# A change to a kernel

A Trainium2 kernel in raw Bass. Each change is traced through the code before it is run; then its result is given, and at the end why.

## The inputs

From the reference program:

~~~python
D_MODEL = 1024
BATCH = 1
SEQ = 512
DEPTH = 2
N_A = DEPTH // 2
N_B = DEPTH - N_A
HEAD_DIM = 64
MEM_LEN = 256
N_MEM_HEADS = 4
MEM_WIDTH = N_MEM_HEADS * HEAD_DIM
MIX_WIDTH = D_MODEL - MEM_WIDTH
CONV_CH = MIX_WIDTH
CONV_WIDTH = 31
N_FOX_HEADS = MIX_WIDTH // HEAD_DIM
D_FF = 2816
FFN_CONV_WIDTH = 3
BLOCK_Q = 128
RMS_EPS = 1e-6
LN_EPS = 1e-5
GRID_W = 64
CHUNK = 128
Q_BLOCK = 128
D_A = D_MODEL // 2
H_A = 8
HD_A = D_A // H_A
D_B = D_MODEL // 2
H_B = D_B // HEAD_DIM
KV_HEADS = 2
Q_PER_KV = H_B // KV_HEADS
D_KV = KV_HEADS * HEAD_DIM
ROPE_AXIS_DIM = HEAD_DIM // 2
ROPE_THETA = 10000.0
EPS = 1e-6
SPLITS = (D_A, D_A, D_A, D_B, D_KV, D_KV, D_B)
D_IN = sum(SPLITS)
D_MIX = D_A + D_B
_drawn_inputs = setup_inputs
def setup_inputs(seed=0):
    out = dict(first_inputs(seed))
    for name, value in second_inputs(seed + 1).items():
        if name != "x":
            out[name + "_2"] = value
    return out
def setup_inputs(seed=0):
    import zlib
    import numpy as np
    out = dict(_drawn_inputs(seed))
    spreads = {}
    factors = {'ln_b': 2.724, 'g_mem': 6.029, 'ln_a_b_2': 3.948, 'q_norm_g_2': 8.0, 'k_norm_g_2': 8.0}
    for name, (base, spread) in spreads.items():
        noise = np.random.default_rng([zlib.crc32(name.encode()), seed]).standard_normal(out[name].shape)
        drawn = base * np.exp(spread * noise) if base else spread * noise
        out[name] = __import__('jax').numpy.asarray(drawn.astype(out[name].dtype))
    for name, factor in factors.items():
        out[name] = (out[name] * factor).astype(out[name].dtype)
    return out
~~~

## The kernel

This version passes the check below. Parts that the changes do not touch are left out, as marked.

~~~python
from contextlib import ExitStack
import concourse.bass as bass
from concourse import mybir
P = 128
T = 512
TM = 256
D = 1024
KT = D // P
HD = 64
MIX = 768
MT = MIX // P
CW = 31
# ... lines 13 to 15 left out
DFF = 2816
FT = DFF // P
QT = T // P
UNIT = KT * P
SLOTS = 4
# ... lines 21 to 35 left out
U_MEM = U_QM0 + 2
U_OUT0 = U_MEM + 8
# ... lines 38 to 48 left out
def accs_before(u):
    n = u
    for first in (U_DN0, U_DN1):
        inside = min(max(u - first, 0), DOWN_UNITS)
        n -= inside - inside // DOWN_PER_TILE
    return n
# ... lines 55 to 79 left out
def two_blocks(nc, wstream, xT, memT, params, consts, rope, wsT, sbT, out):
# ... lines 81 to 85 left out
    MUL, ADD, SUB = ALU.mult, ALU.add, ALU.subtract
    ctx = ExitStack()
    with ctx:
# ... lines 89 to 100 left out
        xs_hi = put("xs_hi", [P, KT, T], f32r)
        xs_lo = put("xs_lo", [P, KT, T], f32r)
# ... lines 103 to 114 left out
        rstd_ln = put("rstd_ln", [P, T], f32, fs_at + (T + 8) * 4)
        rstd = put("rstd", [P, T], f32)
# ... lines 117 to 154 left out
        conv = take("conv", [P, MT, T])
        qm0 = take("qm0", [P, 2, T])
        mem_kv0 = take("mem_kv0", [P, 4, TM])
        vm0 = take("vm0", [P, 2, TM])
        pt0 = [take(f"pt0_{i}", [P, 2, T]) for i in range(2)]
# ... lines 160 to 192 left out
        bank = [ctx.enter_context(nc.psum_tensor(f"bank{i}", [P, T], f32)) for i in range(8)]
        acc = bank[0:2]
        b_stat, b_cast = bank[2], bank[3]
        b_s = [bank[0], bank[1], bank[4], bank[5]]
# ... lines 197 to 199 left out
        def sem(name):
            return ctx.enter_context(nc.semaphore(name))
# ... lines 202 to 206 left out
        unit_in = [sem(f"unit_in{s}") for s in range(SLOTS)]
        unit_hi = sem("unit_hi")
        unit_lo = sem("unit_lo")
        unit_used = sem("unit_used")
        acc_free = sem("acc_free")
        consts_b = sem("consts_b")
        split_hi = sem("split_hi")
        split_lo = sem("split_lo")
# ... lines 215 to 233 left out
        s_norm = sem("s_norm")
# ... lines 235 to 254 left out
        h_lo = sem("h_lo")
# ... lines 256 to 280 left out
            attentions.append(a)
            return a
        def half(h):
            return slice(HD * (h % 2), HD * (h % 2) + HD)
        def mem_attention(name, qm, kv, vm, pt, read):
            return attention(
                name, N_MEM, False,
                lambda h, qt: qm[half(h), h // 2, qt * P:(qt + 1) * P],
# ... lines 289 to 295 stand in the diff
            lambda h, nk: kf[half(h), h // 2, 0:nk],
            lambda h, kt: vf[:, kt, h * HD:(h + 1) * HD], pt1, T, fl[3], 0,
            lambda p: (split_lo, KT * SP_YF + p + 1))
        att_m1 = mem_attention("m1", qm1, mem_kv1, vm1, pt1, lambda p: (split_lo, KT * SP_YF + MT + p + 1))
        att_g = [attention(
            f"gqa{l}", N_GQA, False,
            lambda h, qt: qk[half(h), h // 2, qt * P:(qt + 1) * P],
            lambda h, nk: qk[half(h), 4, 0:nk],
# ... lines 304 to 307 left out
        NORMS = [("x", KT, D, RMS_EPS), ("mem", KT, D, RMS_EPS), ("ln", MT, MIX, LN_EPS), ("f0", KT, D, RMS_EPS),
                 ("b", KT, D, RMS_EPS), ("f1", KT, D, RMS_EPS), ("fin", KT, D, RMS_EPS)]
        for l in range(2):
            NORMS += [(f"pre{l}", KT, D, EPS_2), (f"ln{l}", AT, DA, EPS_2), (f"post{l}", KT, D, EPS_2)]
# ... lines 312 to 316 left out
        STATS = ["x", "mem", "ln", "f0", "b", "f1", "fin", "pre0", "qk0", "ln0", "post0", "pre1", "qk1", "ln1", "post1"]
# ... lines 318 to 327 left out
        def _(sp):
# ... lines 329 to 337 left out
            with sp.Fori(1, groups) as g:
                for s in range(SLOTS):
                    sp.wait_ge(unit_lo, g * SLOTS + s - SLOTS + 1)
                    sp.dma_start(raw[s][:], wstream[g * SLOTS + s]).then_inc(unit_in[s], 16)
            for u in range(groups * SLOTS, UNITS):
                sp.wait_ge(unit_lo, u - SLOTS + 1)
                sp.dma_start(raw[u % SLOTS][:], wstream[u]).then_inc(unit_in[u % SLOTS], 16)
# ... lines 345 to 349 left out
        def _(pool):
            def low(s, u):
                pool.wait_ge(unit_hi, u + 1)
                nc.gpsimd.tensor_tensor(w_lo[s][:].rearrange("p k c -> p (k c)"), raw[s][:],
                                        w_hi[s][:].rearrange("p k c -> p (k c)").bitcast(f32),
                                        SUB).then_inc(unit_lo, 1)
            def scale_probs(a):
                for i in range(a.n):
# ... lines 358 to 360 left out
                    nc.gpsimd.tensor_scalar(prob[b % 3][:, 0:nk], prob[b % 3][:, 0:nk], rinv[:, b % 4:b % 4 + 1],
                                            1.0, MUL, MUL).then_inc(at_p, 1)
# ... lines 363 to 382 left out
        def _(act):
            A = nc.scalar.activation
            own = Tally(act_did, act)
            def high(u, g=0):
                s = u % SLOTS
                if u >= SLOTS:
                    act.wait_ge(unit_used, g * SLOTS + (u - SLOTS + 1))
                act.wait_ge(unit_in[s], g * 16 + (u // SLOTS + 1) * 16)
# ... lines 391 to 395 left out
            def split(no, gain, source, ready=None):
                for k in range(KT):
# ... lines 398 to 400 left out
                    A(xs_hi[:, k, :], source(k), ACT.Copy, **kw).then_inc(split_hi, 1)
# ... lines 402 to 406 left out
            def residual(first, name):
                for m in range(KT):
                    high_for(first + m)
                    act.wait_ge(acc_free, accs_before(first + m) + 1)
                    square(name, m, x[:, m, :])
            def attend(a, hook):
                pairs = a.heads // 2
                for i in range(a.n + 6):
                    if i < a.n:
                        nk = keys_of(a, i % QT)
                        b = a.i0 + i
                        act.wait_ge(at_max, b + 1)
                        if b >= 3:
                            act.wait_ge(at_t, b - 2)
                        A(prob[b % 3][:, 0:nk], b_s[b % 4][:, 0:nk], ACT.Exp, bias=nmax[:, b % 4:b % 4 + 1],
                          accum_out=rsum[:, b % 4:b % 4 + 1]).then_inc(at_exp, 1)
                    if i >= 13 and (i - 13) % 8 == 0 and (i - 13) // 8 < pairs:
                        hook((i - 13) // 8)
            def out_high(a):
                def hook(p):
                    act.wait_ge(at_o, 2 * (a.p0 + p) + 2)
                    A(xs_hi[:, a.tile0 + p, :], b_o[(a.p0 + p) % 2][:], ACT.Copy).then_inc(split_hi, 1)
                return hook
            def values_down(no, dst, src_bank):
                act.wait_ge(vt_up, no + 1)
                A(dst, src_bank, ACT.Copy).then_inc(vt_down, 1)
            def ffn(l, up, dn, name):
# ... lines 434 to 436 left out
                with act.Fori(0, FT // 2) as g:
                    for j in range(2):
# ... lines 439 to 443 left out
                        for e, (src, dst) in enumerate(((u_g, t_g), (u_v, t_v))):
                            act.wait_ge(acc_free, g * 4 + (acc0 + 2 * j + e + 1))
                            if e == 0:
                                act.wait_ge(h_lo, n + (l + 1))
# ... lines 448 to 454 left out
                for m in range(KT):
                    for c in range(DOWN_PER_TILE):
                        high_for(dn + m * DOWN_PER_TILE + c)
                    act.wait_ge(acc_free, accs_before(dn) + m + 1)
# ... lines 459 to 466 left out
            for k in range(KT):
                act.wait_ge(x_normed, k + 1)
                A(xs_hi[:, k, :], x_norm[k % 2][:], ACT.Copy).then_inc(split_hi, 1)
# ... lines 470 to 472 left out
            def conv_share(t):
                act.wait_ge(conv_up, t + 1)
                A(conv[:, t, :], b_s[2 + t % 2][:], ACT.Identity, bias=col("b_dw_a", t)).then_inc(conv_down, 1)
            for t in range(MT):
                high_for(2 * t)
                act.wait_ge(unit_used, 2 * t + 1)
                A(glu[:, t, CW - 1:], acc[0][:], ACT.Identity, bias=col("b_glu", t)).then_inc(acc_free, 1)
# ... lines 480 to 485 left out
                act.wait_ge(unit_used, 2 * t + 2)
                if t >= 2:
                    act.wait_ge(glu_ok, t - 1)
                A(gate[t % 2][:], acc[1][:], ACT.Sigmoid, bias=col("b_glu", MT + t)).then_inc(acc_free, 1)
# ... lines 490 to 498 left out
            for j in range(2):
                high_for(U_QM0 + j)
                act.wait_ge(unit_used, U_QM0 + j + 1)
                A(qm0[:, j, :], acc[j % 2][:], ACT.Copy, scale=HD ** -0.5).then_inc(acc_free, 1)
                if j == 0:
                    conv_share(MT - 1)
            for j in range(8):
                high_for(U_MEM + j)
                act.wait_ge(unit_used, U_MEM + j + 1)
                dst = mem_kv0 if j < 4 else mem_kv1
                A(dst[:, j % 4, :], acc[j % 2][:, 0:TM], ACT.Copy).then_inc(acc_free, 1)
                if j == 4:
                    for t in range(MT):
                        act.wait_ge(s_cent, t + 1)
                        square("ln", t, conv[:, t, :])
# ... lines 514 to 524 stand in the diff
            split(SP_KV, "g_kv", lambda k: x[:, k, :])
            for j in range(2 * MT + 1):
                high_for(U_KVF + j)
                if MT <= j - 1 < 2 * MT:
                    t = j - 1 - MT
                    values_down(VT_F + t, vf[:, :, t * P:(t + 1) * P],
                                b_vt[t % 2][:].rearrange("p (q c) -> p q c", c=P))
            act.wait_ge(unit_used, U_Q)
            split(SP_Q, "g_mix1", lambda k: x[:, k, :])
            F = slice(0, N_FOX)
            act.wait_ge(acc_free, accs_before(U_Q))
# ... lines 536 to 545 left out
            attend(att_f, out_high(att_f))
            attend(att_m1, out_high(att_m1))
# ... lines 548 to 550 left out
            for l in range(2):
                u0 = U_IN2 + l * L2_UNITS
                a0 = accs_before(u0)
                for k in range(KT):
# ... lines 555 to 560 left out
                    A(xs_hi[:, k, :], x[:, k, :], ACT.Copy, scale=col(f"pre_g{l}", k)).then_inc(split_hi, 1)
                    square(f"pre{l}", k, x[:, k, :])
                for j in range(IN2_UNITS):
                    high_for(u0 + j)
                    act.wait_ge(acc_free, a0 + j + 1)
# ... lines 566 to 571 left out
                    if j == 11:
                        for t in range(AT):
                            act.wait_ge(s_cent, MT + AT * l + t + 1)
                            square(f"ln{l}", t, va[:, t, :])
                    if j == 15:
                        for t in range(AT):
                            act.wait_ge(s_norm, MT + AT * l + t + 1)
# ... lines 579 to 588 left out
                for t in range(AT):
                    act.wait_ge(ya_ok, AT * l + t + 1)
                    if t == 0:
                        act.wait_ge(unit_used, u0 + IN2_UNITS)
                    A(xs_hi[:, t, :], ua[:, t, :], ACT.Copy).then_inc(split_hi, 1)
                def gated_high(p):
                    act.wait_ge(yb_ok, AT * l + p + 1)
                    A(xs_hi[:, AT + p, :], gb[:, p, :], ACT.Copy).then_inc(split_hi, 1)
                attend(att_g[l], gated_high)
                for m in range(KT):
                    high_for(u0 + IN2_UNITS + m)
                    act.wait_ge(acc_free, a0 + IN2_UNITS + m + 1)
                    square(f"post{l}", m, o_sb(m))
        @block.vector
        def _(dve):
            V = nc.vector
            own = Tally(dve_did, dve)
# ... lines 606 to 613 stand in the diff
                    V.tensor_tensor(dst, src[0:p, 0:width], by[0:p, 0:width], MUL).then_inc(acc_free, 1)
                else:
                    V.scalar_tensor_tensor(out=dst, in0=src[0:p, 0:width], scalar=factor, in1=by[0:p, 0:width],
                                           op0=MUL, op1=MUL).then_inc(acc_free, 1)
            def split(no, gain, source, ready=None):
                for k in range(KT):
                    dve.wait_ge(split_hi, KT * no + k + 1)
                    kw = 1.0 if gain is None else col(gain, k)
                    V.scalar_tensor_tensor(out=xs_lo[:, k, :], in0=source(k), scalar=kw,
                                           in1=xs_hi[:, k, :].bitcast(f32), op0=MUL, op1=SUB).then_inc(split_lo, 1)
            def add_square(name, k, first_waits=True):
                base = norm_at[name][1]
                dve.wait_ge(squared, base + k + 1)
                src = sq[(base + k) % 2][:]
                if k == 0:
                    V.tensor_copy(sq_sum[:], src).then_inc(sq_added, 1)
                else:
                    dve.wait_ge(sq_added, base + k)
                    V.tensor_tensor(sq_sum[:], sq_sum[:], src, ADD).then_inc(sq_added, 1)
            def invert(name):
# ... lines 634 to 645 left out
                own.link(V.tensor_scalar(m, b_stat[:, 0:w], 1.0 / channels, eps, MUL, ADD))
                own.link(V.tensor_scalar(t.bitcast(i32), m.bitcast(i32), 1, None, ALU.arith_shift_right))
                own.link(V.tensor_scalar(r.bitcast(i32), t.bitcast(i32), -1.0, ROOT_BITS, MUL, ADD))
                for step in range(3):
                    own.link(V.scalar_tensor_tensor(out=t, in0=r, scalar=-0.5, in1=r, op0=MUL, op1=MUL))
# ... lines 651 to 655 left out
            def spread(name, dst, width=T):
                dve.wait_ge(cast_up, cast_no[name] + 1)
                V.tensor_copy(dst[:, 0:width], b_cast[:, 0:width]).then_inc(cast_down, 1)
                dve.wait_ge(cast_down, cast_no[name] + 1)
            def residual(first, name):
                for m in range(KT):
                    u = first + m
                    src = take_acc(u, accs_before(u))
                    V.tensor_tensor(x[:, m, :], x[:, m, :], src[:], ADD).then_inc(acc_free, 1)
                    add_square(name, m)
            def attend(a, hook):
                pairs = a.heads // 2
                for i in range(a.n + 6):
                    if i < a.n:
                        nk = keys_of(a, i % QT)
                        b = a.i0 + i
                        dve.wait_ge(at_s, b + 1)
                        if b >= 4:
                            dve.wait_ge(at_exp, b - 3)
                        V.tensor_reduce(nmax[:, b % 4:b % 4 + 1], b_s[b % 4][:, 0:nk], AX.X, ALU.max,
                                        negate=True).then_inc(at_max, 1)
                    if 1 <= i <= a.n:
                        b = a.i0 + i - 1
                        dve.wait_ge(at_exp, b + 1)
                        if b >= 4:
                            dve.wait_ge(at_p, b - 3)
                        V.reciprocal(rinv[:, b % 4:b % 4 + 1], rsum[:, b % 4:b % 4 + 1]).then_inc(at_inv, 1)
                    if 2 <= i <= a.n + 1:
                        j = i - 2
                        h, qt = j // QT, j % QT
                        nt = keys_of(a, qt) // P
                        b = a.i0 + j
                        dve.wait_ge(at_t, b + 1)
                        if qt == 0 and h >= 2:
                            dve.wait_ge(at_o, 2 * a.p0 + h - 1)
                        V.tensor_copy(a.pt[h % 2][:, 0:nt, qt * P:(qt + 1) * P],
                                      b_t[b % 2][:, 0:nt * P].rearrange("p (k q) -> p k q", q=P)).then_inc(at_pt, 1)
                    if i >= 13 and (i - 13) % 8 == 0 and (i - 13) // 8 < pairs:
                        hook((i - 13) // 8)
# ... lines 695 to 701 stand in the diff
            def ffn(l, up, dn, name):
                acc0 = accs_before(up)
                pairs0 = l * FT
                w0 = PARAMS[f"w_dw_f{l}"]
                own.link(V.memset(u_g[:, 0:2], 0.0))
                V.memset(u_v[:, 0:2], 0.0).then_inc(h_lo, 1)
                dve.wait_ge(h_lo, pairs0 + l + 1)
                with dve.Fori(0, FT // 2) as g:
                    for j in range(2):
                        pair = g * 2 + j
                        n = g * 2 + (pairs0 + j)
                        for e, dst in enumerate((u_g, u_v)):
                            dve.wait_ge(unit_used, g * 4 + (up + 2 * j + e + 1))
                            V.tensor_tensor(dst[:, 2:T + 2], acc[(acc0 + e) % 2][:], rstd[:], MUL).then_inc(acc_free, 1)
                        for e, (src, dst) in enumerate(((u_g, t_g), (u_v, t_v))):
                            ch = pair + e * FT
                            dve.wait_ge(tap0, n * 2 + (e + 1))
                            V.scalar_tensor_tensor(out=dst[:], in0=src[:, 1:1 + T],
                                                   scalar=par[:, bass.ds(ch * 3 + (w0 + 1), 1)], in1=dst[:],
                                                   op0=MUL, op1=ADD).then_inc(tap_mid, 1)
                            dve.wait_ge(tap_mid, n * 2 + (e + 1))
                            V.scalar_tensor_tensor(out=dst[:], in0=src[:, 0:T],
                                                   scalar=par[:, bass.ds(ch * 3 + w0, 1)], in1=dst[:],
                                                   op0=MUL, op1=ADD).then_inc(taps, 1)
                        dve.wait_ge(taps, n * 2 + 2)
                        dve.wait_ge(silu_g, n + 1)
                        V.tensor_tensor(t_g[:], t_g[:], t_v[:], MUL).then_inc(h_mul, 1)
                        dve.wait_ge(h_hi, n + 1)
                        V.tensor_tensor(hid_lo[:, pair, :], t_g[:], hid_hi[:, pair, :].bitcast(f32),
                                        SUB).then_inc(h_lo, 1)
                for m in range(KT):
                    dve.wait_ge(unit_used, dn + (m + 1) * DOWN_PER_TILE)
                    V.tensor_tensor(x[:, m, :], x[:, m, :], acc[(accs_before(dn) + m) % 2][:],
                                    ADD).then_inc(acc_free, 1)
                    add_square(name, m)
            def layer_norm(name, base, src, n):
                dve.wait_ge(sum_up, base[0] + 1)
                for t in range(n):
                    V.scalar_tensor_tensor(out=src[:, t, :], in0=b_vt[1][:], scalar=-1.0 / (n * P), in1=src[:, t, :],
                                           op0=MUL, op1=ADD).then_inc(s_cent, 1)
            def partial_sum(src, n, last):
                own.link(V.tensor_tensor(chan_sum[:], src[:, 0, :], src[:, 1, :], ADD))
                for t in range(2, n):
                    if t < n - 1:
                        own.link(V.tensor_tensor(chan_sum[:], chan_sum[:], src[:, t, :], ADD))
                    else:
                        V.tensor_tensor(chan_sum[:], chan_sum[:], src[:, t, :], ADD).then_inc(s_sum, 1)
# ... lines 749 to 757 left out
            for k in range(KT + 1):
                if k < KT:
                    if k >= 2:
                        dve.wait_ge(split_lo, k - 1)
                    V.scalar_tensor_tensor(out=x_norm[k % 2][:], in0=x[:, k, :], scalar=col("g_mix0", k), in1=rstd[:],
                                           op0=MUL, op1=MUL).then_inc(x_normed, 1)
                if k:
                    dve.wait_ge(split_hi, k)
                    V.tensor_tensor(xs_lo[:, k - 1, :], x_norm[(k - 1) % 2][:], xs_hi[:, k - 1, :].bitcast(f32),
                                    SUB).then_inc(split_lo, 1)
            def conv_finish(t):
# ... lines 769 to 776 left out
                else:
                    V.tensor_tensor(chan_sum[:], chan_sum[:], conv[:, t, :], ADD).then_inc(s_sum, 1)
            def conv_tile(t):
                dve.wait_ge(acc_free, 2 * t + 2)
                V.tensor_tensor(glu[:, t, CW - 1:], glu[:, t, CW - 1:], gate[t % 2][:], MUL).then_inc(glu_ok, 1)
# ... lines 782 to 784 left out
                for tap in range(DVE_TAPS):
                    c = chain[tap % 2][:]
                    window, weight = glu[:, t, tap:tap + T], col("w_dw_a", t * CW + tap)
                    if tap < 2:
                        own.did(V.tensor_scalar(c, window, weight, None, MUL))
                    else:
                        dve.wait_ge(dve_did, own.n - 1)
                        own.did(V.scalar_tensor_tensor(out=c, in0=window, scalar=weight, in1=c, op0=MUL, op1=ADD))
            def mem_low(k):
                dve.wait_ge(memsplit_hi, k + 1)
                V.tensor_tensor(mem_lo[:, k, :], memx[:, k, :], mem_hi[:, k, :].bitcast(f32),
                                SUB).then_inc(memsplit_lo, 1)
            for t in range(MT):
# ... lines 798 to 809 left out
                if t == 4:
                    spread("mem", rstd_m, TM)
                    for k in range(KT):
                        V.scalar_tensor_tensor(out=memx[:, k, :], in0=memx[:, k, :], scalar=col("g_mem", k),
                                               in1=rstd_m[:], op0=MUL, op1=MUL).then_inc(mem_normed, 1)
                    for k in range(KT):
                        mem_low(k)
            conv_finish(MT - 1)
            layer_norm("ln", (0,), conv, MT)
# ... lines 819 to 831 stand in the diff
            spread("f0", rstd)
            ffn(0, U_UP0, U_DN0, "b")
            split(SP_KV, "g_kv", lambda k: x[:, k, :])
            invert("b")
            spread("b", rstd)
            for t in range(MT):
                scaled(kf[:, t, :], U_KVF + t)
            for t in range(MT):
                if t >= 2:
                    dve.wait_ge(vt_up, VT_F + t - 1)
                scaled(vst[t % 2][:], U_KVF + MT + t)
            F = slice(0, N_FOX)
            scaled(fl[0][F, :], U_KVF + 2 * MT)
            dve.wait_ge(acc_free, accs_before(U_Q))
# ... lines 846 to 849 left out
            own.link(V.tensor_tensor(fl[0][F, :], fl[1][F, :], fl[2][F, :], SUB))
            own.link(V.memset(fl[2][F, :], 1.0))
            V.tensor_tensor_scan(fl[3][F, :], fl[2][F, :], fl[0][F, :], 0.0, MUL, ADD).then_inc(f_done, 1)
            for t in range(MT):
                scaled(qf[:, t, :], U_Q + t, factor=HD ** -0.5)
            for t in range(2):
                scaled(qm1[:, t, :], U_Q + MT + t, factor=HD ** -0.5)
            attend(att_f, out_low(att_f, SP_YF))
            attend(att_m1, out_low(att_m1, SP_YF))
# ... lines 859 to 861 left out
            spread("f1", rstd)
            ffn(1, U_UP1, U_DN1, "fin")
            invert("fin")
            spread("fin", rstd)
            def enter(l, update):
                for k in range(KT + 1):
                    if k < KT:
                        update(k)
                    if k > 0 and l < 2:
                        j = k - 1
                        dve.wait_ge(split_hi, KT * (SP_C0, SP_C1)[l] + j + 1)
                        V.scalar_tensor_tensor(out=xs_lo[:, j, :], in0=x[:, j, :], scalar=col(f"pre_g{l}", j),
                                               in1=xs_hi[:, j, :].bitcast(f32), op0=MUL, op1=SUB).then_inc(split_lo, 1)
                        add_square(f"pre{l}", j)
            def final_norm(k):
                V.scalar_tensor_tensor(out=x[:, k, :], in0=x[:, k, :], scalar=col("g_final", k), in1=rstd[:],
                                       op0=MUL, op1=MUL).then_inc(x_new, 1)
            enter(0, final_norm)
            for l in range(2):
                u0 = U_IN2 + l * L2_UNITS
                a0 = accs_before(u0)
                invert(f"pre{l}")
                spread(f"pre{l}", rstd)
                dve.wait_ge(l2_in, 48 + 32 * l)
# ... lines 886 to 892 stand in the diff
                        dve.wait_ge(rot_up, 5 * l + t + 1)
                        own.link(V.tensor_tensor(roped[:], b_s[2 + t % 2][:], rope_sb[:, 1, :], MUL))
                        own.link(V.tensor_tensor(qk[:, t, :], qk[:, t, :], rope_sb[:, 0, :], MUL))
                        V.tensor_tensor(qk[:, t, :], qk[:, t, :], roped[:], ADD).then_inc(rope_ok, 1)
                        dve.wait_ge(rope_ok, 5 * l + t + 1)
                    if j == 7:
                        invert(f"qk{l}")
                    if j == 9:
                        dve.wait_ge(acc_free, a0 + 10)
                        partial_sum(va, AT, None)
                    if 9 <= j < 14:
                        t = j - 9
                        dve.wait_ge(cast_up, cast_no[f"qk{l}"] + t + 1)
                        V.scalar_tensor_tensor(out=qk[:, t, :], in0=qk[:, t, :], scalar=HD ** -0.5 if t < 4 else 1.0,
                                               in1=b_cast[:], op0=MUL, op1=MUL).then_inc(cast_down, 1)
                    if j == 10:
                        layer_norm(f"ln{l}", (1 + l,), va, AT)
                    if j == 11:
                        for t in range(AT):
                            add_square(f"ln{l}", t)
                    if j == 12:
                        invert(f"ln{l}")
                    if j == 14:
                        spread(f"ln{l}", rstd_ln)
                        for t in range(AT):
                            V.tensor_tensor(va[:, t, :], va[:, t, :], rstd_ln[:], MUL).then_inc(s_norm, 1)
                    if 15 <= j < 19:
                        t = j - 15
                        dve.wait_ge(ga_silu, AT * l + t + 1)
                        own.link(V.tensor_tensor(ua[:, t, :], ua[:, t, :], ga[(14 + t) % 2][:], MUL))
                    if j >= 18:
                        t = j - 18
                        dve.wait_ge(z_up, AT * l + t + 1)
                        own.link(V.tensor_tensor(va[:, t, :].rearrange("p (c i) -> p c i", i=P),
                                                 b_s[2 + t % 2][:].rearrange("p (c i) -> p c i", i=P),
                                                 sb_sb[:, t:t + 1, :].to_broadcast([P, QT, P]), ADD))
                        V.tensor_tensor(ua[:, t, :], ua[:, t, :], va[:, t, :], MUL).then_inc(ya_ok, 1)
                no = (SP_YC0, SP_YC1)[l]
                for t in range(AT):
                    dve.wait_ge(split_hi, KT * no + t + 1)
                    V.tensor_tensor(xs_lo[:, t, :], ua[:, t, :], xs_hi[:, t, :].bitcast(f32), SUB).then_inc(split_lo, 1)
                def low(p):
                    dve.wait_ge(split_hi, KT * no + AT + p + 1)
                    V.tensor_tensor(xs_lo[:, AT + p, :], gb[:, p, :], xs_hi[:, AT + p, :].bitcast(f32),
                                    SUB).then_inc(split_lo, 1)
                def gated(p):
                    dve.wait_ge(at_o, 2 * (att_g[l].p0 + p) + 2)
                    dve.wait_ge(gb_silu, AT * l + p + 1)
                    V.tensor_tensor(gb[:, p, :], b_o[(att_g[l].p0 + p) % 2][:], gb[:, p, :], MUL).then_inc(yb_ok, 1)
                    if p:
                        low(p - 1)
                attend(att_g[l], gated)
                low(AT - 1)
                for m in range(KT):
                    u = u0 + IN2_UNITS + m
                    src = take_acc(u, accs_before(u))
                    V.tensor_copy(o_sb(m), src[:]).then_inc(acc_free, 1)
                    add_square(f"post{l}", m)
                invert(f"post{l}")
                spread(f"post{l}", rstd)
                def post(k):
                    own.link(V.scalar_tensor_tensor(out=o_sb(k), in0=o_sb(k), scalar=col(f"post_g{l}", k), in1=rstd[:],
                                                    op0=MUL, op1=MUL))
                    V.tensor_tensor(x[:, k, :], x[:, k, :], o_sb(k), ADD).then_inc(x_new, 1)
                enter(l + 1, post)
        @block.tensor
        def _(pe):
            MM = nc.tensor.matmul
            def products(dst, slot, k, hi, lo, start, stop):
# ... lines 962 to 978 stand in the diff
                count = NORMS[norm_at[name][0]][1]
                pe.wait_ge(sq_added, base + count)
                n = stat_no[name]
                if n:
                    pe.wait_ge(stat_inv, n)
                for q in range(tiles):
                    last = MM(b_stat[:, q:q + 1], src[:, q * P:(q + 1) * P], ones[:, 0:1], start=True, stop=True)
                last.then_inc(stat_up, 1)
            def cast(name, tiles=QT):
                c = cast_no[name]
                pe.wait_ge(stat_inv, stat_no[name] + 1)
                if c:
                    pe.wait_ge(cast_down, c)
                for q in range(tiles):
                    last = MM(b_cast[:, q * P:(q + 1) * P], small[:, q:q + 1].to_broadcast([P, P]), ident,
                              start=True, stop=True)
                last.then_inc(cast_up, 1)
            def values_up(no, src, parts):
                if no >= 2:
                    pe.wait_ge(vt_down, no - 1)
                b = b_vt[0 if no >= VT_C0 else no % 2 if no < VT_F else (no - VT_F) % 2]
                for q in range(parts):
                    last = nc.tensor.transpose(b[:, q * P:(q + 1) * P], src[:, q * P:(q + 1) * P], ident)
                last.then_inc(vt_up, 1)
            def attend(a):
                def scores(i):
                    b = a.i0 + i
                    h, qt = i // QT, i % QT
                    nk = keys_of(a, qt)
                    if b >= 4:
                        pe.wait_ge(at_exp, b - 3)
                    dst = b_s[b % 4][:, 0:nk]
                    last = MM(dst, a.q_of(h, qt), a.k_of(h, nk), start=True, stop=not a.causal)
                    if a.causal:
                        MM(dst, ident[0:N_FOX, h:h + 1].to_broadcast([N_FOX, P]), a.gates[0:N_FOX, 0:nk],
                           start=False, stop=False)
                        last = MM(b_s[b % 4][:, nk - P:nk], ident_b[:], mask_b[:], start=False, stop=True)
                    last.then_inc(at_s, 1)
                def transposes(i):
                    b = a.i0 + i
                    pe.wait_ge(at_p, b + 1)
                    if b >= 2:
                        pe.wait_ge(at_pt, b - 1)
                    for k in range(keys_of(a, i % QT) // P):
                        last = nc.tensor.transpose(b_t[b % 2][:, k * P:(k + 1) * P],
                                                   prob[b % 3][:, k * P:(k + 1) * P], ident)
                    last.then_inc(at_t, 1)
                def output(h):
                    p = a.p0 + h // 2
                    pe.wait_ge(at_pt, a.i0 + QT * (h + 1))
                    if h % 2 == 0 and p >= 2:
                        pair = p - 2
                        b = [c for c in attentions if c.p0 <= pair][-1]
                        s, v = b.read(pair - b.p0)
                        pe.wait_ge(s, v)
                    nt = a.keys // P
                    for k in range(nt):
                        q0 = k * P if a.causal else 0
                        last = MM(b_o[p % 2][half(h), q0:T], a.v_of(h, k), a.pt[h % 2][:, k, q0:T],
                                  start=(k == 0), stop=(k == nt - 1))
                    last.then_inc(at_o, 1)
                for i in range(3):
                    scores(i)
                for i in range(a.n):
                    transposes(i)
                    if i + 3 < a.n:
                        scores(i + 3)
                    if i % QT == 1 and i > QT:
                        output(i // QT - 1)
                output(a.heads - 1)
            def ffn(l, up, dn, name, no):
                a0 = accs_before(up)
                for j in range(4):
                    hook = None
                    if j == 0:
                        hook = lambda: stat(name)
                    if j == 1:
                        hook = lambda: cast(name)
                    unit(up + j, a0 + j, first=KT * no if j == 0 else None, hook=hook)
                with pe.Fori(1, UP_UNITS // 4) as g:
# ... lines 1059 to 1070 stand in the diff
                                if t < FT:
                                    last = products(acc[(a0 + m) % 2][:], u % SLOTS, k, hid_hi[:, t, :],
                                                    hid_lo[:, t, :], t == 0, t == FT - 1)
                            last.then_inc(unit_used, 1)
            pe.wait_ge(consts_in, 16)
            stat("x")
            cast("x")
            for j in range(2 * MT + 2):
                unit(j, j, first=KT * SP_A if j == 0 else None)
                if j >= 2 and j % 2 == 0:
# ... lines 1081 to 1085 left out
                    for tap in range(PE_TAPS):
                        last = MM(b_s[2 + t % 2][:], diag[:, tap, :],
                                  glu[:, t, DVE_TAPS + tap:DVE_TAPS + tap + T], start=tap == 0, stop=tap == PE_TAPS - 1)
                    last.then_inc(conv_up, 1)
                if j == 9:
                    stat("mem", sqm_sum, 2)
                if j == 11:
                    cast("mem", 2)
            for j in range(8):
                unit(U_MEM + j, accs_before(U_MEM + j), mem_hi, mem_lo, TM, first=0 if j == 0 else None,
                     first_sem=memsplit_lo)
# ... lines 1097 to 1099 left out
                if j == 5:
                    stat("ln")
            pe.wait_ge(acc_free, accs_before(U_OUT0))
            cast("ln")
            pe.wait_ge(s_cent, MT)
            for t in range(2):
                values_up(VT_M0 + t, mem_kv0[:, 2 + t, :], 2)
            pe.wait_ge(vt_down, VT_M0 + 2)
# ... lines 1108 to 1116 stand in the diff
                     hook=(lambda: stat("b")) if j == 0 else (lambda: cast("b")) if j == 1 else None)
                if j > MT:
                    t = j - 1 - MT
                    pe.wait_ge(acc_free, accs_before(U_KVF + MT + t) + 1)
                    values_up(VT_F + t, vst[t % 2], QT)
            for j in range(KT):
                unit(U_Q + j, accs_before(U_Q + j), first=KT * SP_Q if j == 0 else None)
            pe.wait_ge(acc_free, accs_before(U_OUT1))
# ... lines 1125 to 1130 left out
            attend(att_f)
            attend(att_m1)
            pe.wait_ge(at_exp, att_m1.i0 + att_m1.n)
            pe.wait_ge(split_lo, KT * (SP_YF + 1))
            for m in range(KT):
                unit(U_OUT1 + m, accs_before(U_OUT1 + m))
            ffn(1, U_UP1, U_DN1, "f1", SP_F1)
            stat("fin")
            cast("fin")
            for l in range(2):
# ... lines 1141 to 1148 stand in the diff
                        if t >= 2:
                            pe.wait_ge(rope_ok, 5 * l + t - 1)
                        MM(b_s[2 + t % 2][:], rotm, qk[:, t, :], start=True, stop=True).then_inc(rot_up, 1)
                    if j == 7:
                        n = stat_no[f"qk{l}"]
                        pe.wait_ge(q_sq, 5 * (l + 1))
                        pe.wait_ge(stat_inv, n)
                        for t in range(5):
                            for q in range(QT):
                                c = 2 * (t * QT + q)
                                last = MM(b_stat[:, c:c + 2], sq_qk[:, t, q * P:(q + 1) * P], headsel,
                                          start=True, stop=True)
                        last.then_inc(stat_up, 1)
                    if j == 8:
                        pe.wait_ge(acc_free, a0 + 6)
                        values_up(VT_C0 + l, vch, QT)
                    if 9 <= j < 14:
# ... lines 1166 to 1168 left out
                        for q in range(QT):
                            for h in range(2):
                                c = 2 * (t * QT + q) + h
                                last = MM(b_cast[HD * h:HD * (h + 1), q * P:(q + 1) * P],
                                          small[:, c:c + 1].to_broadcast([P, HD]), ident, start=True, stop=True)
                        last.then_inc(cast_up, 1)
# ... lines 1175 to 1177 left out
                    if j == 12:
                        stat(f"ln{l}")
                    if j == 14:
                        cast(f"ln{l}")
                    if j in (16, 17):
                        pe.wait_ge(s_act, AT * (l + 1))
                        pe.wait_ge(vt_down, VT_C0 + l + 1)
                        for c in (2 * (j - 16), 2 * (j - 16) + 1):
# ... lines 1186 to 1188 left out
                            for t in range(AT):
                                last = nc.tensor.transpose(b_vt[c % 2][:, t * P:(t + 1) * P],
                                                           va[:, t, c * P:(c + 1) * P], ident)
                            last.then_inc(tok_up, 1)
                    if j >= 18:
# ... lines 1194 to 1199 left out
                        for c in range(QT):
                            for h in range(2):
                                last = MM(b_s[2 + t % 2][HD * h:HD * (h + 1), c * P:(c + 1) * P],
                                          va_tok[:, c, t * P + HD * h:t * P + HD * (h + 1)], ws_sb[:, 2 * t + h, :],
                                          start=True, stop=True)
                        last.then_inc(z_up, 1)
                pe.wait_ge(acc_free, a0 + IN2_UNITS)
                pe.wait_ge(cast_down, cast_no[f"ln{l}"] + 1)
# ... lines 1208 to 1210 left out
                pe.wait_ge(split_lo, KT * ((SP_YC0, SP_YC1)[l] + 1))
# ... lines 1212 to 1324 left out
~~~

## The check

Each version is built for the chip and then run in the instruction-level simulator with its race detector on. The run must end, and the outputs must be finite and agree with the reference within bounds. A version can fail by a data race, a semaphore race, a deadlock, NaN or inf, wrong values, a read of memory that it has not written, or a refusal by the build. The simulator fills memory that was never written with NaN and refuses most reads of bytes that still belong to an earlier tile.

## Change 1, to the kernel above

~~~diff
--- before.py
+++ after.py
@@ -289,7 +289,7 @@
                 lambda h, nk: kv[half(h), h // 2, 0:nk],
                 lambda h, kt: vm[:, kt, h * HD:(h + 1) * HD], pt, TM, None, MT, read)
         (SP_A, SP_YA, SP_F0, SP_KV, SP_Q, SP_YF, SP_F1, SP_C0, SP_YC0, SP_C1, SP_YC1) = range(11)
-        att_m0 = mem_attention("m0", qm0, mem_kv0, vm0, pt0, lambda p: (split_lo, KT * SP_YA + MT + p + 1))
+        att_m0 = mem_attention("m0", qm0, mem_kv0, vm0, pt0, lambda p: (split_lo, KT * SP_YA + p + 1))
         att_f = attention(
             "fox", N_FOX, True,
             lambda h, qt: qf[half(h), h // 2, qt * P:(qt + 1) * P],
@@ -514,11 +514,11 @@
             for t in range(2):
                 values_down(VT_M0 + t, vm0[:, :, t * P:(t + 1) * P],
                             b_vt[t][:, 0:TM].rearrange("p (k c) -> p k c", c=P))
+            attend(att_m0, out_high(att_m0))
             for t in range(MT):
                 act.wait_ge(s_norm, t + 1)
                 own.link(A(conv[:, t, :], conv[:, t, :], ACT.Silu, scale=col("ln_g", t), bias=col("ln_b", t)))
                 A(xs_hi[:, t, :], conv[:, t, :], ACT.Copy).then_inc(split_hi, 1)
-            attend(att_m0, out_high(att_m0))
             residual(U_OUT0, "f0")
             split(SP_F0, "g_ffn0", lambda k: x[:, k, :])
             ffn(0, U_UP0, U_DN0, "b")
@@ -606,8 +606,10 @@
             def take_acc(u, a):
                 dve.wait_ge(unit_used, u + 1)
                 return acc[a % 2]
-            def scaled(dst, u, width=T, by=None, factor=None):
+            def scaled(dst, u, width=T, by=None, factor=None, bank=None):
                 src = take_acc(u, accs_before(u))
+                if bank is not None:
+                    src = bank
                 by = rstd if by is None else by
                 p = dst.shape[0]
                 if factor is None:
@@ -695,7 +697,8 @@
             def out_low(a, no):
                 def hook(p):
                     k = a.tile0 + p
-                    dve.wait_ge(split_hi, KT * no + k + 1)
+                    nth = p if no == SP_YA else k
+                    dve.wait_ge(split_hi, KT * no + nth + 1)
                     V.tensor_tensor(xs_lo[:, k, :], b_o[(a.p0 + p) % 2][:], xs_hi[:, k, :].bitcast(f32),
                                     SUB).then_inc(split_lo, 1)
                 return hook
@@ -819,13 +822,15 @@
             for t in range(MT):
                 add_square("ln", t)
             invert("ln")
-            spread("ln", rstd_ln)
-            for t in range(MT):
-                V.tensor_tensor(conv[:, t, :], conv[:, t, :], rstd_ln[:], MUL).then_inc(s_norm, 1)
-            for t in range(MT):
-                dve.wait_ge(split_hi, KT * SP_YA + t + 1)
-                V.tensor_tensor(xs_lo[:, t, :], conv[:, t, :], xs_hi[:, t, :].bitcast(f32), SUB).then_inc(split_lo, 1)
+            spread("ln", rstd)
             attend(att_m0, out_low(att_m0, SP_YA))
+            for t in range(MT + 2):
+                if t < MT:
+                    V.tensor_tensor(conv[:, t, :], conv[:, t, :], rstd[:], MUL).then_inc(s_norm, 1)
+                if t >= 2:
+                    dve.wait_ge(split_hi, KT * SP_YA + t + 1)
+                    V.tensor_tensor(xs_lo[:, t - 2, :], conv[:, t - 2, :], xs_hi[:, t - 2, :].bitcast(f32),
+                                    SUB).then_inc(split_lo, 1)
             residual(U_OUT0, "f0")
             split(SP_F0, "g_ffn0", lambda k: x[:, k, :])
             invert("f0")
@@ -886,7 +891,7 @@
                 for j in range(IN2_UNITS):
                     dst = (qk[:, j, :] if j < 5 else vch[:] if j == 5 else va[:, j - 6, :] if j < 10
                            else ua[:, j - 10, :] if j < 14 else ga[j % 2][:] if j < 18 else gb[:, j - 18, :])
-                    scaled(dst, u0 + j)
+                    scaled(dst, u0 + j, bank=b_s[2] if j == 2 else None)
                     if 6 <= j < 11:
                         t = j - 6
                         dve.wait_ge(q_gain, 5 * l + t + 1)
@@ -962,17 +967,36 @@
                 MM(dst, w_hi[slot][:, k, :], hi, start=start, stop=False)
                 MM(dst, w_hi[slot][:, k, :], lo, start=False, stop=False)
                 return MM(dst, w_lo[slot][:, k, :], hi, start=False, stop=stop)
-            def unit(u, a, hi=xs_hi, lo=xs_lo, width=T, first=None, hook=None, g=0, first_sem=None):
+            def unit(u, a, hi=xs_hi, lo=xs_lo, width=T, first=None, hook=None, g=0, first_sem=None, lead=0):
                 slot = u % SLOTS
                 pe.wait_ge(unit_lo, g * SLOTS + (u + 1))
                 if a >= 2:
                     pe.wait_ge(acc_free, g * SLOTS + (a - 1))
                 for k in range(KT):
                     if first is not None:
-                        pe.wait_ge(split_lo if first_sem is None else first_sem, first + k + 1)
+                        pe.wait_ge(split_lo if first_sem is None else first_sem, first + min(k + lead, KT - 1) + 1)
                     last = products(acc[a % 2][:, 0:width], slot, k, hi[:, k, :], lo[:, k, :], k == 0, k == KT - 1)
                     if k == 3 and hook is not None:
                         hook()
+                last.then_inc(unit_used, 1)
+            def enter_layer(u, a, first, name):
+                for e in range(2):
+                    pe.wait_ge(unit_lo, u + e + 1)
+                pe.wait_ge(acc_free, a)
+                for k in range(KT):
+                    pe.wait_ge(split_lo, first + k + 1)
+                    for e in range(2):
+                        last = products(acc[(a + e) % 2][:], (u + e) % SLOTS, k, xs_hi[:, k, :], xs_lo[:, k, :],
+                                        k == 0, k == KT - 1)
+                        if k == KT - 1:
+                            last.then_inc(unit_used, 1)
+                stat(name)
+                pe.wait_ge(unit_lo, u + 3)
+                for k in range(KT):
+                    last = products(b_s[2][:], (u + 2) % SLOTS, k, xs_hi[:, k, :], xs_lo[:, k, :],
+                                    k == 0, k == KT - 1)
+                    if k == 5:
+                        cast(name)
                 last.then_inc(unit_used, 1)
             def stat(name, src=sq_sum, tiles=QT):
                 _, base = norm_at[name]
@@ -1059,12 +1083,13 @@
                     for j in range(4):
                         unit(up + j, a0 + j, g=g)
                 a0 = accs_before(dn)
-                pe.wait_ge(h_lo, (l + 1) * (FT + 1))
                 with pe.Fori(0, 2) as g:
                     for m in range(4):
                         pe.wait_ge(acc_free, g * 4 + (a0 + m - 1))
                         for c in range(DOWN_PER_TILE):
                             u = dn + m * DOWN_PER_TILE + c
+                            if m == 0:
+                                pe.wait_ge(h_lo, l * (FT + 1) + 1 + min(FT, (c + 1) * KT))
                             pe.wait_ge(unit_lo, g * (4 * DOWN_PER_TILE) + (u + 1))
                             for k in range(KT):
                                 t = c * KT + k
@@ -1108,9 +1133,8 @@
             pe.wait_ge(cast_down, cast_no["ln"] + 1)
             attend(att_m0)
             pe.wait_ge(at_exp, att_m0.i0 + att_m0.n)
-            pe.wait_ge(split_lo, KT * (SP_YA + 1))
             for m in range(KT):
-                unit(U_OUT0 + m, accs_before(U_OUT0 + m))
+                unit(U_OUT0 + m, accs_before(U_OUT0 + m), first=KT * SP_YA if m == 0 else None, lead=KT - MT)
             ffn(0, U_UP0, U_DN0, "f0", SP_F0)
             for j in range(2 * MT + 1):
                 unit(U_KVF + j, accs_before(U_KVF + j), first=KT * SP_KV if j == 0 else None,
@@ -1141,8 +1165,10 @@
                 u0 = U_IN2 + l * L2_UNITS
                 a0 = accs_before(u0)
                 for j in range(IN2_UNITS):
-                    unit(u0 + j, a0 + j, first=KT * (SP_C0, SP_C1)[l] if j == 0 else None,
-                         hook=(lambda: stat(f"pre{l}")) if j == 0 else (lambda: cast(f"pre{l}")) if j == 1 else None)
+                    if j == 0:
+                        enter_layer(u0, a0, KT * (SP_C0, SP_C1)[l], f"pre{l}")
+                    if j >= 3:
+                        unit(u0 + j, a0 + j)
                     if 6 <= j < 11:
                         t = j - 6
                         pe.wait_ge(q_gain, 5 * l + t + 1)
~~~

### Trace

1. The hunks in order.
   - att_m0's read threshold becomes KT·SP_YA + p + 1 on split_lo.
   - ACT: `attend(att_m0, ...)` moves ahead of the Silu loop (xs_hi, split_hi).
   - DVE `scaled` gains `bank`.
   - `out_low` uses nth = p for SP_YA.
   - DVE: "ln" spreads to rstd instead of rstd_ln; attention comes first, then one skewed normalise/split loop (s_norm, split_lo).
   - The layer-2 unit j=2 is drained from b_s[2], which is bank[4].
   - PE: `unit` gains `lead`; new `enter_layer` (banks 0, 1, 4); the ffn's h_lo wait is divided by c; the block wait on split_lo before U_OUT0 becomes waits per k; the layer loop uses `enter_layer` for j=0..2.

2. Is the split_hi order consistent? With B = KT·SP_YA, SP_YA=1 and B=8, ACT's attention writes xs_hi[6], xs_hi[7] and brings split_hi to 9 and 10. The Silu loop then gives 11..16 for tiles 0..5. DVE's hook for p=0 waits 8+0+1=9, and p=1 waits 10. In the loop, t=2 waits 11 for tile 0, t=4 waits 13 for tile 2, and t=7 waits 16 for tile 5. Each value matches its tile. att_m1 passes SP_YF, so nth = k = 6, 7, as before.

3. split_lo: DVE increments 9, 10 for tiles 6, 7, then 11..16 for tiles 0..5. The PE unit with lead=2 waits 8+min(k+2,7)+1: k=0 waits 11 (tile 0), k=3 waits 14 (tile 3), k=5 waits 16, and k=6, 7 wait 16. All agree. The later units m=1..7 have no wait, but PE has already met 16. att_f's pairs that reuse b_o wait on `b.read(pair - b.p0)`, that is 9 and 10, exactly the reads of m0's b_o.

4. Can the new order of ACT and DVE hang? att_m0 has 4 heads, n=16, so i runs 0..21 and hooks fire at i=13 and 21 on both engines. ACT's attend needs at_max, which DVE gives inside its own attend after invert and spread. Spread needs PE's `cast("ln")`, which precedes PE's `attend(att_m0)`. PE waits cast_down before attending. Then DVE normalises t=0,1,2 before its first wait on split_hi, and ACT needs only s_norm t+1. At t=3 DVE first issues normalise 3, then waits for ACT's tile 1. Nothing in that ring closes.

5. Is rstd free? Its last visible earlier use in block one is the x_norm loop on DVE; the next write is `spread("f0", rstd)`. Only DVE instructions among the printed lines use it, and `spread` waits its own cast_down before returning, so the normalisation reads landed data. rstd_ln sits over another allocation at fs_at; dropping it here removes a value that would have had to survive attention. Between the last normalisation and spread f0 stand the split_hi waits, which come from ACT after s_norm.

6. What did DVE's earlier completion of conv protect? conv must now survive att_m0. Its `take` stands beside qm0, mem_kv0, vm0 and pt0, each taken separately. prob, nmax and rsum are allocated in lines left out; no printed line places them over conv.

7. Overwriting xs_hi[6:8] earlier: the previous contents feed units through U_QM0+1. ACT has waited `unit_used` to U_QM0+2 and further through U_MEM before attending, so those PE reads are over. DVE's xs_lo write follows split_hi, which carries that order.

8. The wait removed before U_OUT0: acc banks 0 and 1 were score banks. `pe.wait_ge(at_exp, att_m0.i0 + att_m0.n)` remains, and every exp follows DVE's maximum of the same bank. The output data are covered by step 3.

9. ffn: h_lo rises by 1 for the memsets and by FT=22 for the pairs, 23 per layer. For l=0 the waits are 9, 17, 23; for l=1 they are 32, 40, 46. Unit c reads t=8c..8c+7, so pairs 0..7 need 1+8, and c=2 reads 16..21, needing 1+22. hid_lo follows h_hi, so hid_hi is ordered as well. At m=0 the accumulator wait is a0-1, which frees the bank used by a0-2; m=1 waits a0, covering the last up unit even though the full h_lo wait is gone. At g=1 the same h_lo values are already met. Could PE start earlier than weights allow? `unit_lo` still guards each unit.

10. `enter_layer`: it waits unit_lo for two units and acc_free ≥ a, so both acc banks are drained. The interleaved groups lie in acc[a%2] and acc[(a+1)%2], different banks, so each start clears only its own bits; the Trainium skill's PSUM page puts the zero region at one bank by the written quadrants. unit_used is raised on the k=7 product of e=0, then of e=1, in unit order. MATMULs complete in program order by the TensorE page.

11. The third unit goes to b_s[2]. Earlier readers of bank 4 include ACT's exp and DVE's maxima in attention, and at l=1 the z additions. The new layer's split_lo and acc_free ≥ a come after DVE has passed those uses, and at_exp precedes the drained outputs. `cast` at k=5 writes bank 3 and `stat` writes bank 2, so no open group is cleared. DVE's `scaled` still calls take_acc, waiting unit_used ≥ u0+3, then reads bank 4: one PSUM input with rstd in SBUF, legal.

12. Rewrites of bank 4: the rotation at j=6 writes b_s[2]. PE's unit j=6 waits acc_free ≥ a0+5, and DVE drains in order, so j=2 (count a0+3) is done. Unit j=3 waits a0+2, which frees acc[(a0+1)%2]; j=4 waits a0+3. Skipping one acc use leaves both parities safe.

13. Can `enter_layer` hang? DVE's first drain needs `spread(pre)`, whose cast is now inside unit 2. So unit_lo must reach u0+3 before ACT passes `act.wait_ge(acc_free, a0 + 1)`, after only `high_for(u0)`. The old code had the cast in unit 1 and needed a lookahead of at least one; the new needs two. `high(u)` waits unit_used u-SLOTS+1, so high(u0+2) needs only u0-1 and high(u0+3) needs u0: four slots permit a lookahead of three. The body of `high_for` is left out, so the actual number is not visible. stat waits for all eight squares, which ACT and DVE supply before reaching the drains, and invert does not need unit 2.

14. No printed line shows a fault. The riskiest new access is the bank-4 unit, closed against the rotation by j=6's acc_free wait of a0+5 and on its input side by `take_acc`. The remaining doubts are the unseen lookahead in `high_for`, which would give a hang if it were one, and unseen overlays. The forecast is a pass.

Verdict before the run: it passes the check (chance of passing: 79 in 100).

### Result

The version passed the check.

## Why change 1 passed

A near version read memory that it had not written, or went out of bounds:

~~~text
RuntimeError: Attempt to read data for sbuf tensor rstd_ln_72 (id: 29) accessed memory that's potentially conflicting with
  - prob1_69 (line 99, 
~~~

From that version to this one:

~~~diff
--- before.py
+++ after.py
@@ -823,9 +823,9 @@
                 add_square("ln", t)
             invert("ln")
-            spread("ln", rstd_ln)
+            spread("ln", rstd)
             attend(att_m0, out_low(att_m0, SP_YA))
             for t in range(MT + 2):
                 if t < MT:
-                    V.tensor_tensor(conv[:, t, :], conv[:, t, :], rstd_ln[:], MUL).then_inc(s_norm, 1)
+                    V.tensor_tensor(conv[:, t, :], conv[:, t, :], rstd[:], MUL).then_inc(s_norm, 1)
                 if t >= 2:
                     dve.wait_ge(split_hi, KT * SP_YA + t + 1)
~~~

The place most easily broken is the lifetime of the "ln" scale. In the kernel before the change, `spread("ln", rstd_ln)` and all six products with `rstd_ln[:]` stood before `attend(att_m0, ...)` on the vector queue, so the scale was finished with before that attention's probability tiles were written. The change puts the attention between the spread and the products, so the scale must live through it.

`rstd_ln` is put at an explicit place, `fs_at + (T + 8) * 4`. The near version kept it, and the message says that a read of `rstd_ln_72` met bytes conflicting with `prob1_69`. The attention writes `prob[b % 3]` through the Exp activation, so the later read in `V.tensor_tensor(conv[:, t, :], conv[:, t, :], rstd_ln[:], MUL)` is likely the one refused; the instruction is not named.

The passing version spreads into and multiplies by `rstd`, declared as `put("rstd", [P, T], f32)` with no explicit place. No printed line of `attend` touches it, and the next visible write is `spread("f0", rstd)`, later on the same engine. The deciding rule is the check's own: most reads of bytes that now belong to another tile are refused. The overlay itself comes from the message, since the line that places `prob1` is left out.

On a chip. No chip run of this version is shown, and a pass in the simulator leaves that open.

The trace in hindsight. Step 5 decided it: it noted that `rstd_ln` "sits over another allocation at fs_at" and that the new order would make it "survive attention", and it followed `rstd` to its next writer. The near run confirms this and names the tile as `prob1`. Step 14 ranked the bank-4 unit as the riskiest access; the near run shows that the scale's lifetime was the place that had actually failed.

Recounted, the split_hi values 9 to 16, the h_lo values 9, 17, 23 and 32, 40, 46, and the a0+5 wait all hold. Step 13 rested on the left-out body of `high_for` and step 6 on left-out placements. The pass settles, for the simulator, that neither stopped this run.

To carry over. When a value's last read is moved past a phase that writes other buffers, check whether its tile was placed at an explicit address shared with one of them, and whether the tile that replaces it has any writer before the moved read.
